# A change to a kernel

A Trainium2 kernel in Tile for eight cores. Each change is traced through the code before it is run; then its result is given, and at the end why.

## The inputs

From the reference program:

~~~python
D_MODEL = 1024
BATCH = 1
SEQ = 512
DEPTH = 1
MEM_LEN = 256
MIX_WIDTH = 768
N_BRANCHES = 3
RNN_BLOCKS = 8
RNN_BLOCK = MIX_WIDTH // RNN_BLOCKS
RNN_CONV = 4
LRU_C = 8.0
GLA_HEADS = 4
GLA_DK = MIX_WIDTH // 2 // GLA_HEADS
GLA_DV = MIX_WIDTH // GLA_HEADS
GLA_LOW_RANK = 16
GLA_NORMALIZER = 16.0
GLA_CHUNK = 64
MEM_HEADS = 4
MEM_HEAD_DIM = MIX_WIDTH // MEM_HEADS
D_FF = 3 * D_MODEL
FFN_CONV = 3
EPS = 1e-6
IN_SPLITS = (MIX_WIDTH, GLA_HEADS * GLA_DK, GLA_HEADS * GLA_DK, GLA_HEADS * GLA_DV,
             GLA_HEADS * GLA_DV, GLA_LOW_RANK, MEM_HEADS * MEM_HEAD_DIM, N_BRANCHES * D_MODEL)
N_IN = sum(IN_SPLITS)
kernel_name = "hybrid_rglru_gla_memxattn_convffn"
~~~

The reference program's inputs, by name, type and shape, before any split over the cores:

~~~text
x: bfloat16 [1, 512, 1024]
mem: bfloat16 [1, 256, 1024]
norm_mix: bfloat16 [1, 1024]
w_in: bfloat16 [1, 1024, 6928]
rnn_conv_w: bfloat16 [1, 4, 768]
rnn_conv_b: bfloat16 [1, 768]
rg_w_a: bfloat16 [1, 8, 96, 96]
rg_b_a: bfloat16 [1, 8, 96]
rg_w_x: bfloat16 [1, 8, 96, 96]
rg_b_x: bfloat16 [1, 8, 96]
rg_lambda: bfloat16 [1, 768]
gla_w_decay: bfloat16 [1, 16, 384]
gla_b_decay: bfloat16 [1, 384]
gla_norm: bfloat16 [1, 768]
mem_norm: bfloat16 [1, 1024]
w_mem_kv: bfloat16 [1, 1024, 1536]
w_branch: bfloat16 [1, 3, 768, 1024]
w_out: bfloat16 [1, 1024, 1024]
norm_ffn: bfloat16 [1, 1024]
w_up: bfloat16 [1, 1024, 6144]
ffn_conv_w: bfloat16 [1, 3, 6144]
ffn_conv_b: bfloat16 [1, 6144]
w_down: bfloat16 [1, 3072, 1024]
final_norm: bfloat16 [1024]
~~~

## The kernel

This version passes the check below.

~~~python
import concourse.bass as bass
import concourse.tile as tile
from concourse import mybir
BF = mybir.dt.bfloat16
F32 = mybir.dt.float32
A = mybir.AluOpType
ACT = mybir.ActivationFunctionType
ALL8 = ("core_a", "core_b", "hbm")
EPS = 1e-6
ET = mybir.EngineType
NLE = "natural_log_exp_and_others"
EXPO = "exp_and_others"
GELU = "gelu_apprx_tanh_and_others"
def input_shard_spec():
    return {
        "rnn_conv_w": (None, None, ALL8),
        "rnn_conv_b": (None, ALL8),
        "rg_w_a": (None, ALL8, None, None),
        "rg_b_a": (None, ALL8, None),
        "rg_w_x": (None, ALL8, None, None),
        "rg_b_x": (None, ALL8, None),
        "rg_lambda": (None, ALL8),
        "gla_w_decay": (None, None, ("core_a", "core_b")),
        "gla_b_decay": (None, ("core_a", "core_b")),
        "gla_norm": (None, ALL8),
        "w_branch": (None, None, None, ALL8),
        "w_out": (None, None, ALL8),
        "norm_ffn": (None, ALL8),
        "w_down": (None, None, ALL8),
        "final_norm": (ALL8,),
    }
def kernel(tc, ins, outs):
    nc = tc.nc
    out = outs[0]
    x = ins["x"]
    mem = ins["mem"]
    w_in = ins["w_in"]
    w_kv = ins["w_mem_kv"]
    w_up = ins["w_up"]
    sp, act, dve, pool, pe = nc.sync, nc.scalar, nc.vector, nc.gpsimd, nc.tensor
    pid_s = sp.partition_id()
    pid_g = pool.partition_id()
    half_off = (pe.partition_id() % 2) * 256
    half2 = (dve.partition_id() % 2) * 2
    with (
        tc.sbuf_pool(name="w", bufs=1) as wp,
        tc.psum_pool(name="ps", bufs=8) as pp,
    ):
        def T(shape, dt, name, tag=None, bufs=None):
            kw = {}
            if tag:
                kw["tag"] = tag
            if bufs:
                kw["bufs"] = bufs
            return wp.tile(shape, dt, name=name, **kw)
        def PS(name):
            return pp.tile([128, 512], F32, name=name, tag="mm")
        ga = T([96, 8, 512], BF, "ga")
        gb = T([96, 8, 512], BF, "gb")
        gc = T([96, 8, 2, 256], BF, "gc")
        gm = [T([128, 8, 256], BF, f"gm{s}") for s in range(2)]
        gx = [T([128, 8, 260], BF, f"gx{s}") for s in range(2)]
        gact = [[T([128, 8, 256], BF, f"gact{s}{j}") for j in range(3)] for s in range(2)]
        gy = [T([128, 8, 260], BF, f"gy{s}") for s in range(2)]
        recv = [ga, gb, gc, *gm, *gx, *gact[0], *gact[1], *gy]
        with (
            tc.collective(
                replica_groups=[list(range(8))],
                shared_outs=[t[:] for t in recv],
                sems=len(recv),
            ) as cc,
            tc.manual_schedule(engines={ET.PE, ET.Activation, ET.DVE, ET.Pool, ET.SP}),
        ):
            sem_of = {id(t): s for t, s in zip(recv, cc.sems)}
            def gather(dst, src):
                s = sem_of[id(dst)]
                pat = "R p f -> S p R f" if len(dst.shape) == 3 else "R p a f -> S p R a f"
                inc = cc.remote_dma_broadcast_einops(dst[:], src, remote_sem=s, repeat=pat)
                cc.wait_inc(s, inc, acquire=[dst[:]])
            act.preload_act_table_set(NLE)
            ident = T([128, 128], BF, "ident")
            pool.memset(ident[:], 0.0)
            pool.affine_select(out=ident[:], in_=ident[:], compare_op=A.not_equal, fill=1.0, base=0,
                               pattern=[[-1, 128]], channel_multiplier=1)
            ones = T([128, 128], BF, "ones")
            dve.memset(ones[:], 1.0)
            cst = T([128, 4], F32, "cst")
            dve.memset(cst[:, 0:1], EPS)
            dve.memset(cst[:, 1:2], 1.0)
            dve.memset(cst[:, 2:3], 1e-30)
            dve.memset(cst[:, 3:4], -1.3862943611198906)
            c_eps, c_one, c_tiny, c_lnq = (cst[:, i:i + 1] for i in range(4))
            mhalf = T([128, 2], F32, "mhalf")
            dve.memset(mhalf[:], -0.5)
            rmask = T([96, 8, 64], F32, "rmask", tag="tR")
            dve.memset(rmask[:], 1.0)
            dve.memset(rmask[:, :, 0:1], 0.0)
            zz = T([112, 3 + 512], BF, "zz")
            dve.memset(zz[0:96, 0:3], 0.0)
            def pload(shape, dt, name, src, sub=None):
                t = T(shape, dt, name)
                pool.dma_start(out=t[:] if sub is None else sub(t), in_=src)
                return t
            nmix_f = pload([128, 8], F32, "nmix_f", ins["norm_mix"][0].rearrange("(k p) -> p k", p=128))
            wdec = pload([112, 96], BF, "wdec", ins["gla_w_decay"][0], lambda t: t[96:112, :])
            bdec_f = pload([96, 1], F32, "bdec_f", ins["gla_b_decay"][0].unsqueeze(1))
            rcw_f = pload([96, 4], F32, "rcw_f", ins["rnn_conv_w"][0].rearrange("k c -> c k"))
            rcb_f = pload([96, 1], F32, "rcb_f", ins["rnn_conv_b"][0].unsqueeze(1))
            rlam_f = pload([96, 1], F32, "rlam_f", ins["rg_lambda"][0].unsqueeze(1))
            rga = pload([96, 96], BF, "rga", ins["rg_w_a"][0, 0])
            rgx = pload([96, 96], BF, "rgx", ins["rg_w_x"][0, 0])
            rba_f = pload([96, 1], F32, "rba_f", ins["rg_b_a"][0, 0].unsqueeze(1))
            rbx_f = pload([96, 1], F32, "rbx_f", ins["rg_b_x"][0, 0].unsqueeze(1))
            nmem_f = pload([128, 8], F32, "nmem_f", ins["mem_norm"][0].rearrange("(k p) -> p k", p=128))
            gln_f = pload([96, 1], F32, "gln_f", ins["gla_norm"][0].unsqueeze(1))
            nffn_f = pload([128, 1], F32, "nffn_f", ins["norm_ffn"][0].unsqueeze(1))
            fcw_f = T([128, 2, 3, 3], F32, "fcw_f")
            fcb_f = T([128, 2, 3], F32, "fcb_f")
            xt = T([128, 4, 1024], BF, "xt", tag="tA")
            for j in range(4):
                sp.dma_start(out=xt[:, j, :], in_=x[0, j * 128:(j + 1) * 128, :])
            memt = T([128, 2, 1024], BF, "memt", tag="tG")
            def kcols(src, c0, n):
                return src[0, :, bass.ds(c0, n)].rearrange("(k p) n -> p k n", p=128)
            def wcols(name, src, c0, n):
                t = T([128, 8, n], BF, name)
                sp.dma_start(out=t[:], in_=kcols(src, c0, n))
                return t
            head = pid_s // 2
            other = pid_s + 1 - 2 * (pid_s % 2)
            wrd = T([128, 8, 112], BF, "wrd")
            sp.dma_start(out=wrd[:, :, 0:96], in_=kcols(w_in, pid_s * 96, 96))
            sp.dma_start(out=wrd[:, :, 96:112], in_=w_in[0, :, 3072:3088].rearrange("(k p) n -> p k n", p=128))
            wk = wcols("wk", w_in, head * 96 + 1152, 96)
            wq = wcols("wq", w_in, head * 96 + 768, 96)
            wv = T([128, 8, 2, 96], BF, "wv")
            sp.dma_start(out=wv[:, :, 0, :], in_=kcols(w_in, pid_s * 96 + 1536, 96))
            sp.dma_start(out=wv[:, :, 1, :], in_=kcols(w_in, other * 96 + 1536, 96))
            for j in range(2):
                sp.dma_start(out=memt[:, j, :], in_=mem[0, j * 128:(j + 1) * 128, :])
            wg = wcols("wg", w_in, pid_s * 96 + 2304, 96)
            wkv = T([128, 8, 2, 192], BF, "wkv", tag="tW")
            for e in range(2):
                sp.dma_start(out=wkv[:, :, e, :], in_=kcols(w_kv, head * 192 + 768 * e, 192))
            wmq = wcols("wmq", w_in, head * 192 + 3088, 192)
            wgt = [wcols(f"wgt{n}", w_in, pid_s * 128 + (3856 + 1024 * n), 128) for n in range(3)]
            wb = T([96, 3, 8, 128], BF, "wb")
            for n in (0, 1, 2):
                sp.dma_start(out=wb[:, n], in_=ins["w_branch"][0, n].rearrange("(r p) d -> p r d", p=96))
            xc = T([128, 4, 128], BF, "xc")
            sp.dma_start(out=xc[:], in_=x[0, :, bass.ds(pid_s * 128, 128)].rearrange("(j p) d -> p j d", p=128))
            wo = T([128, 8, 128], BF, "wo")
            sp.dma_start(out=wo[:], in_=ins["w_out"][0].rearrange("(k p) d -> p k d", p=128))
            wu = T([128, 8, 2, 384], BF, "wu")
            for gv in range(2):
                sp.dma_start(out=wu[:, :, gv, :], in_=kcols(w_up, pid_s * 384 + 3072 * gv, 384))
            wd = T([128, 8, 3, 128], BF, "wd", tag="tW")
            sp.dma_start(out=wd[:], in_=ins["w_down"][0].rearrange("(r p j) d -> p r j d", p=128, j=3))
            junk_a = T([128, 1024], BF, "junk_a")
            junk_v = T([128, 1024], BF, "junk_v", tag="tJ")
            def stat(eng, src, j, ssq):
                if eng is act:
                    act.activation(junk_a[:], src[:, j, :], ACT.Square, accum_out=ssq[:, j:j + 1])
                else:
                    dve.scalar_tensor_tensor(junk_v[:], src[:, j, :], 1.0, src[:, j, :], A.mult, A.mult,
                                             accum_out=ssq[:, j:j + 1])
            def rstd_small(rst, ssq):
                act.activation(rst, ssq, ACT.Ln, bias=c_eps, scale=1.0 / 1024)
                act.activation(rst, rst, ACT.Exp, scale=-0.5)
            def scaled(eng, dst, src, sc):
                if eng is act:
                    act.mul(dst, src, sc)
                else:
                    dve.tensor_scalar(dst, src, sc, None, A.mult)
            hT = T([128, 8, 512], BF, "hT", tag="tB")
            ssqx = T([128, 4], F32, "ssqx")
            rstx = T([128, 4], F32, "rstx")
            ones_f = T([128, 128], F32, "ones_f")
            dve.memset(ones_f[:], 1.0)
            banks = [PS(f"trx{k}") for k in range(8)]
            stat(act, xt, 0, ssqx)
            stat(dve, xt, 1, ssqx)
            for hx in range(2):
                for j in (2 * hx, 2 * hx + 1):
                    for k in range(8):
                        pe.matmul(banks[k][:, j * 128:(j + 1) * 128], xt[:, j, k * 128:(k + 1) * 128], ident[:],
                                  start=True, stop=True)
                cs = slice(hx * 256, (hx + 1) * 256)
                for k in range(8):
                    scaled(act if k % 2 == 0 else dve, hT[:, k, cs], banks[k][:, cs], nmix_f[:, k:k + 1])
            stat(act, xt, 2, ssqx)
            stat(dve, xt, 3, ssqx)
            rstd_small(rstx[:], ssqx[:])
            dgx = T([128, 4, 128], F32, "dgx", tag="dg")
            for j in range(4):
                scaled(dve if j % 2 == 0 else act, dgx[:, j, :], ident[:], rstx[:, j:j + 1])
            def mm8(ps, m, w, k0=0, k1=8):
                for k in range(k0, k1):
                    pe.matmul(ps[0:m, :], w(k), hT[:, k, :], start=(k == 0), stop=(k == 7))
            def proj_T(w, m, name):
                ps = PS(name)
                mm8(ps, m, w)
                return ps
            ps_rd = proj_T(lambda k: wrd[:, k, :], 112, "ps_rd")
            ps_bc = PS("ps_bc")
            for j in range(4):
                pe.matmul(ps_bc[:, j * 128:(j + 1) * 128], ones_f[:], dgx[:, j, :], start=True, stop=True)
            rbc = T([128, 512], F32, "rbc")
            act.copy(rbc[:], ps_bc[:])
            dve.tensor_tensor(zz[:, 3:515], ps_rd[0:112, :], rbc[0:112, :], A.mult)
            rdiag = T([96, 4, 96], BF, "rdiag")
            for k in range(4):
                pool.tensor_scalar(rdiag[:, k, :], ident[0:96, 0:96], rcw_f[:, k:k + 1], None, A.mult)
            hb = T([96, 2], F32, "hb")
            pool.tensor_scalar(hb[:, 0:1], rba_f[:], 0.5, None, A.mult)
            pool.tensor_scalar(hb[:, 1:2], rbx_f[:], 0.5, None, A.mult)
            gn4 = T([96, 1], F32, "gn4")
            pool.tensor_scalar(gn4[:], gln_f[:], 0.25, None, A.mult)
            mask = T([128, 128], BF, "mask")
            pool.memset(mask[:], 1.0)
            pool.affine_select(out=mask[:], in_=mask[:], compare_op=A.is_ge, fill=0.0, base=0,
                               pattern=[[1, 128]], channel_multiplier=-1)
            pool.memset(mask[0:64, 64:128], 0.0)
            for gv in range(2):
                pool.dma_start(out=fcw_f[:, gv], in_=ins["ffn_conv_w"][0, :, bass.ds(pid_g * 384 + 3072 * gv, 384)].rearrange("k (p j) -> p k j", j=3))
                pool.dma_start(out=fcb_f[:, gv, :], in_=ins["ffn_conv_b"][0, bass.ds(pid_g * 384 + 3072 * gv, 384)].rearrange("(p j) -> p j", j=3))
            fnb = pload([128, 128], F32, "fnb", ins["final_norm"][:].partition_broadcast(128))
            ps_k = PS("ps_k")
            mm8(ps_k, 96, lambda k: wk[:, k, :], 0, 4)
            ps_dec = PS("ps_dec")
            pe.matmul(ps_dec[0:96, :], wdec[96:112, :], zz[96:112, 3:515], start=True, stop=True)
            ps_xr = PS("ps_xr")
            for k in range(4):
                pe.matmul(ps_xr[0:96, :], rdiag[:, k, :], zz[0:96, k:k + 512], start=(k == 0), stop=(k == 3))
            mm8(ps_k, 96, lambda k: wk[:, k, :], 4, 8)
            ab = T([96, 512], F32, "ab", tag="tC")
            lsm = T([96, 512], F32, "lsm", tag="tD")
            gcum = T([96, 512], F32, "gcum", tag="tE")
            kb = T([96, 512], F32, "kb", tag="kq", bufs=2)
            qb = T([96, 512], F32, "qb", tag="kq", bufs=2)
            lam = T([96, 2], F32, "lam")
            act.activation(lam[:, 0:1], rlam_f[:], ACT.Abs)
            act.activation(lam[:, 0:1], lam[:, 0:1], ACT.Exp, scale=-1.0)
            act.activation(lam[:, 0:1], lam[:, 0:1], ACT.Ln, bias=c_one[0:96])
            act.activation(ab[:], ps_dec[0:96, :], ACT.Abs, bias=bdec_f[:])
            act.activation(ab[:], ab[:], ACT.Exp, scale=-1.0)
            act.activation(ab[:], ab[:], ACT.Ln, bias=c_one[0:96])
            dve.tensor_scalar(lsm[:], ps_dec[0:96, :], bdec_f[:], 0.0, A.add, A.min)
            xr = T([96, 512], BF, "xr")
            dve.tensor_scalar(xr[:], ps_xr[0:96, :], rcb_f[:], None, A.add)
            dve.tensor_scalar(lam[:, 1:2], rlam_f[:], 0.0, 4.0, A.min, A.mult)
            dve.scalar_tensor_tensor(lam[:, 1:2], lam[:, 0:1], -4.0, lam[:, 1:2], A.mult, A.add)
            dve.tensor_tensor(lsm[:], lsm[:], ab[:], A.subtract)
            dve.tensor_tensor_scan(gcum[:], rmask[:].rearrange("p a b -> p (a b)"), lsm[:], 0.0, A.mult, A.add)
            dve.tensor_tensor(kb[:], ps_k[0:96, :], rbc[0:96, :], A.mult)
            ps_q = proj_T(lambda k: wq[:, k, :], 96, "ps_q")
            ps_ra, ps_rx = PS("ps_ra"), PS("ps_rx")
            pe.matmul(ps_ra[0:96, :], rga[:], xr[:], start=True, stop=True)
            pe.matmul(ps_rx[0:96, :], rgx[:], xr[:], start=True, stop=True)
            ep = T([96, 512], F32, "ep")
            en = T([96, 512], F32, "en", tag="tF")
            act.activation(en[:], gcum[:], ACT.Exp, scale=-1.0 / 16)
            act.activation(ep[:], gcum[:], ACT.Exp, scale=1.0 / 16)
            ke = T([96, 512], BF, "ke")
            qe = T([96, 512], BF, "qe")
            dve.tensor_tensor(ke[:], kb[:], en[:], A.mult)
            dve.scalar_tensor_tensor(qb[:], ps_q[0:96, :], 96.0 ** -0.5, rbc[0:96, :], A.mult, A.mult)
            dve.tensor_tensor(qe[:], qb[:], ep[:], A.mult)
            vt = T([128, 4, 192], BF, "vt")
            def v_step(h2):
                ps = PS(f"ps_v{h2}")
                for jj in range(2):
                    j = 2 * h2 + jj
                    for k in range(8):
                        pe.matmul(ps[:, jj * 192:(jj + 1) * 192], hT[:, k, j * 128:(j + 1) * 128],
                                  wv[:, k].rearrange("p a b -> p (a b)"), start=(k == 0), stop=(k == 7))
                for jj in range(2):
                    j = 2 * h2 + jj
                    act.mul(vt[:, j, :], ps[:, jj * 192:(jj + 1) * 192], rstx[:, j:j + 1])
            ssqm = T([128, 2], F32, "ssqm")
            rstm = T([128, 2], F32, "rstm")
            stat(act, memt, 0, ssqm)
            v_step(0)
            stat(act, memt, 1, ssqm)
            rstd_small(rstm[:], ssqm[:])
            dgm = T([128, 2, 128], F32, "dgm", tag="dg")
            for j in range(2):
                scaled(act, dgm[:, j, :], ident[:], rstm[:, j:j + 1])
            v_step(1)
            act.preload_act_table_set(EXPO)
            thr = T([96, 512], F32, "thr")
            thi = T([96, 512], F32, "thi")
            aa = T([96, 512], F32, "aa", tag="tF")
            ta = T([96, 512], F32, "ta")
            act.activation(thr[:], ps_ra[0:96, :], ACT.Tanh, bias=hb[:, 0:1], scale=0.5)
            act.activation(thi[:], ps_rx[0:96, :], ACT.Tanh, bias=hb[:, 1:2], scale=0.5)
            mT = T([128, 8, 256], BF, "mT", tag="tM")
            for kk in range(4):
                ps = PS(f"trm{kk}")
                for e in range(2):
                    for j in range(2):
                        pe.matmul(ps[:, e * 256 + j * 128:e * 256 + (j + 1) * 128],
                                  memt[:, j, (2 * kk + e) * 128:(2 * kk + e + 1) * 128], ident[:], start=True, stop=True)
                for e in range(2):
                    k = 2 * kk + e
                    scaled(act if e == 0 else dve, mT[:, k, :], ps[:, e * 256:(e + 1) * 256], nmem_f[:, k:k + 1])
            ps_kt = PS("ps_kt")
            for j in range(4):
                pe.matmul(ps_kt[:, j * 96:(j + 1) * 96], ke[:, j * 128:(j + 1) * 128], ident[0:96, 0:96],
                          start=True, stop=True)
            ket = T([128, 4, 96], BF, "ket")
            dve.tensor_copy(ket[:].rearrange("p a b -> p (a b)"), ps_kt[:, 0:384])
            ps_sc = PS("ps_sc")
            for j in range(4):
                s = slice(j * 128, (j + 1) * 128)
                pe.matmul(ps_sc[:, s], ke[:, s], qe[:, s], start=True, stop=True)
            scT = T([128, 4, 128], BF, "scT")
            dve.tensor_tensor(scT[:], ps_sc[:].rearrange("p (a b) -> p a b", a=4),
                              mask[:].unsqueeze(1).to_broadcast([128, 4, 128]), A.mult)
            act.activation(ta[:], thr[:], ACT.Tanh, bias=lam[:, 1:2], scale=lam[:, 1:2])
            st = T([96, 7, 192], BF, "st", tag="tS1")
            tst = [None]
            def kv_step(c):
                j, r = c // 2, (c % 2) * 64
                pk = PS(f"ps_kv{c}")
                pe.matmul(pk[0:96, 0:192], ket[r:r + 64, j, :], vt[r:r + 64, j, :], start=True, stop=True)
                tn = T([96, 192], F32, f"tst{c}", tag="tst", bufs=3)
                if c == 0:
                    dve.tensor_copy(tn[:], pk[0:96, 0:192])
                else:
                    dve.scalar_tensor_tensor(tn[:], tst[0][:], ep[:, c * 64 - 1:c * 64], pk[0:96, 0:192], A.mult, A.add)
                act.mul(st[:, c, :], tn[:], ep[:, c * 64 + 63:c * 64 + 64])
                tst[0] = tn
            ps_g = PS("ps_g")
            for k in range(8):
                mm8(ps_g, 96, lambda k: wg[:, k, :], k, k + 1)
                if k < 7:
                    kv_step(k)
            act.activation(aa[:], thr[:], ACT.Exp, bias=lam[:, 1:2], scale=lam[:, 1:2])
            zg = T([96, 512], F32, "zg", tag="kq", bufs=2)
            thg = T([96, 512], F32, "thg", tag="tE")
            dve.tensor_tensor(zg[:], ps_g[0:96, :], rbc[0:96, :], A.mult)
            act.activation(thg[:], zg[:], ACT.Tanh, scale=0.5)
            ps_bm = PS("ps_bm")
            for j in range(2):
                pe.matmul(ps_bm[0:96, j * 128:(j + 1) * 128], ones_f[:, 0:96], dgm[:, j, :], start=True, stop=True)
            ps_mk = PS("ps_mk")
            for e in range(2):
                for k in range(8):
                    pe.matmul(ps_mk[0:96, e * 256:(e + 1) * 256], wkv[:, k, 0, e * 96:(e + 1) * 96], mT[:, k, :],
                              start=(k == 0), stop=(k == 7))
            rbm = T([96, 256], F32, "rbm")
            act.copy(rbm[:], ps_bm[0:96, 0:256])
            mkT = T([96, 2, 256], BF, "mkT")
            dve.tensor_tensor(mkT[:], ps_mk[0:96, :].rearrange("p (a b) -> p a b", a=2),
                              rbm[:].unsqueeze(1).to_broadcast([96, 2, 256]), A.mult)
            po = [PS("ps_o0"), PS("ps_o1")]
            for hf in range(2):
                for j in range(4):
                    s = slice(j * 128, (j + 1) * 128)
                    pe.matmul(po[hf][0:96, s], vt[:, j, hf * 96:(hf + 1) * 96], scT[:, j, :], start=(j == 0), stop=False)
                    for c in (2 * j, 2 * j + 1):
                        if c == 0:
                            continue
                        sc = slice(c * 64, (c + 1) * 64)
                        pe.matmul(po[hf][0:96, sc], st[:, c - 1, hf * 96:(hf + 1) * 96], qe[:, sc],
                                  start=False, stop=(c == 7))
            sq = T([96, 2, 512], BF, "sq", tag="tS0")
            for hf in range(2):
                act.activation(sq[:, hf, :], po[hf][0:96, :], ACT.Square)
            act.preload_act_table_set(NLE)
            mqT = T([96, 2, 256], BF, "mqT")
            ps_mq = PS("ps_mq")
            for e in range(2):
                for k in range(8):
                    pe.matmul(ps_mq[0:96, e * 256:(e + 1) * 256], wmq[:, k, e * 96:(e + 1) * 96],
                              hT[:, k, bass.ds(half_off, 256)], start=(k == 0), stop=(k == 7))
            act.copy(mqT[:].rearrange("p a b -> p (a b)"), ps_mq[0:96, :])
            rown = T([128, 4], F32, "rown")
            SC = 192.0 ** -0.5
            dve.tensor_scalar(rown[:, 0:2], rstx[:, bass.ds(half2, 2)], SC, None, A.mult)
            dve.tensor_scalar(rown[:, 2:4], rown[:, 0:2], -1.0, None, A.mult)
            dve.scalar_tensor_tensor(thg[:], thg[:], 1.0, zg[:], A.add, A.mult)
            dve.scalar_tensor_tensor(thg[:], po[0][0:96, :], gn4[:], thg[:], A.mult, A.mult)
            ps_ss = PS("ps_ss")
            for hf in range(2):
                pe.matmul(ps_ss[0:96, :], ones[0:96, 0:96], sq[:, hf, :], start=(hf == 0), stop=(hf == 1))
            ps_s = PS("ps_s")
            for t in range(2):
                for e in range(2):
                    pe.matmul(ps_s[:, t * 256:(t + 1) * 256], mqT[:, e, t * 128:(t + 1) * 128], mkT[:, e, :],
                              start=(e == 0), stop=(e == 1))
            mx = T([128, 2], F32, "mx")
            sm = T([128, 2], F32, "sm")
            dve.reduce_max(mx[:], ps_s[:].rearrange("p (a b) -> p a b", a=2), axis=mybir.AxisListType.X)
            dve.tensor_tensor(mx[:], mx[:], rown[:, 2:4], A.mult)
            l2 = T([96, 512], F32, "l2", tag="tC")
            ro = T([96, 512], F32, "ro", tag="tD")
            act.activation(ro[:], ps_ss[0:96, :], ACT.Ln, bias=c_eps[0:96], scale=1.0 / 192)
            act.activation(ro[:], ro[:], ACT.Exp, scale=-0.5)
            pr = T([128, 2, 256], F32, "pr", tag="tJ")
            prb = T([128, 2, 256], BF, "prb")
            for t in range(2):
                act.activation(pr[:, t, :], ps_s[:, t * 256:(t + 1) * 256], ACT.Exp, bias=mx[:, t:t + 1],
                               scale=rown[:, t:t + 1], accum_out=sm[:, t:t + 1])
            dve.reciprocal(sm[:], sm[:])
            for t in range(2):
                dve.tensor_scalar(prb[:, t, :], pr[:, t, :], sm[:, t:t + 1], 0.5, A.mult, A.mult)
            ob = T([96, 512], BF, "ob")
            dve.tensor_tensor(ob[:], thg[:], ro[:], A.mult)
            gather(gb, ob[:])
            act.activation(l2[:], ta[:], ACT.Ln, bias=c_one[0:96], scale=-1.0)
            act.activation(ta[:], ta[:], ACT.Ln, bias=c_tiny[0:96], scale=-2.0)
            dve.scalar_tensor_tensor(thi[:], thi[:], 1.0, xr[:], A.add, A.mult)
            dve.tensor_tensor(ta[:], ta[:], l2[:], A.subtract)
            act.activation(ta[:], ta[:], ACT.Exp, bias=c_lnq[0:96], scale=0.5)
            act.preload_act_table_set(GELU)
            dve.tensor_tensor(thi[:], thi[:], ta[:], A.mult)
            oa = T([96, 512], BF, "oa")
            dve.tensor_tensor_scan(oa[:], aa[:], thi[:], 0.0, A.mult, A.add)
            gather(ga, oa[:])
            mv = T([128, 2, 192], BF, "mv")
            ps_mv = PS("ps_mv")
            for e in range(2):
                for k in range(8):
                    pe.matmul(ps_mv[:, e * 192:(e + 1) * 192], mT[:, k, e * 128:(e + 1) * 128], wkv[:, k, 1, :],
                              start=(k == 0), stop=(k == 7))
            for e in range(2):
                act.mul(mv[:, e, :], ps_mv[:, e * 192:(e + 1) * 192], rstm[:, e:e + 1])
            thn = T([128, 3, 512], BF, "thn", tag="tG")
            def gate_step(n):
                ps = proj_T(lambda k: wgt[n][:, k, :], 128, f"ps_gt{n}")
                zt = T([128, 512], F32, f"zt{n}", tag="kq", bufs=2)
                dve.tensor_tensor(zt[:], ps[:], rbc[:], A.mult)
                act.activation(thn[:, n, :], zt[:], ACT.Tanh, scale=0.5)
            gate_step(0)
            ps_pt = PS("ps_pt")
            for m_ in range(2):
                for t in range(2):
                    pe.matmul(ps_pt[:, m_ * 256 + t * 128:m_ * 256 + (t + 1) * 128], prb[:, t, m_ * 128:(m_ + 1) * 128],
                              ident[:], start=True, stop=True)
            pT = T([128, 2, 256], BF, "pT")
            act.copy(pT[:].rearrange("p a b -> p (a b)"), ps_pt[:])
            gate_step(1)
            ps_oc = PS("ps_oc")
            for e in range(2):
                for m_ in range(2):
                    pe.matmul(ps_oc[0:96, e * 256:(e + 1) * 256], mv[:, m_, e * 96:(e + 1) * 96], pT[:, m_, :],
                              start=(m_ == 0), stop=(m_ == 1))
            oc = T([96, 2, 256], BF, "oc")
            act.copy(oc[:].rearrange("p a b -> p (a b)"), ps_oc[0:96, :])
            gather(gc, oc[:])
            gate_step(2)
            fdiag = T([128, 2, 3, 3, 128], BF, "fdiag", tag="tM")
            for gv in range(2):
                for j in range(3):
                    for k in range(3):
                        dve.tensor_scalar(fdiag[:, gv, j, k, :], ident[:], fcw_f[:, gv, k, j:j + 1], None, A.mult)
            mg = [T([128, 256], BF, f"mg{s}") for s in range(2)]
            def proj_step(s):
                tl = slice(s * 256, (s + 1) * 256)
                tm = T([128, 3, 256], BF, f"tm{s}", tag=f"tS{s}")
                for n, g in ((0, ga), (1, gb), (2, gc)):
                    ps = PS(f"ps_p{s}{n}")
                    for r in range(8):
                        rhs = gc[:, 2 * (r // 2) + s, r % 2, :] if n == 2 else g[:, r, tl]
                        pe.matmul(ps[:, 0:256], wb[:, n, r, :], rhs, start=(r == 0), stop=(r == 7))
                    dve.scalar_tensor_tensor(tm[:, n, :], thn[:, n, tl], 1.0, ps[:, 0:256], A.add, A.mult)
                    if n == 1:
                        dve.tensor_tensor(tm[:, 0, :], tm[:, 0, :], tm[:, 1, :], A.add)
                dve.tensor_tensor(mg[s][:], tm[:, 0, :], tm[:, 2, :], A.add)
                gather(gm[s], mg[s][:])
            def put_hilo(dst, v):
                dve.tensor_copy(dst[:, 256:258], v)
                dve.tensor_tensor(dst[:, 258:260], v, dst[:, 256:258], A.subtract)
            x2b = [T([128, 256], BF, f"x2b{s}") for s in range(2)]
            def wout_step(s):
                ps = PS(f"ps_wo{s}")
                for t in range(2):
                    pe.matmul(ps[:, t * 128:(t + 1) * 128], xc[:, 2 * s + t, :], ident[:], start=(t == 0), stop=False)
                for k in range(8):
                    pe.matmul(ps[:, 0:256], wo[:, k, :], gm[s][:, k, :], start=False, stop=(k == 7))
                xs = T([128, 260], BF, f"xs{s}")
                sqx = T([128, 256], BF, f"sqx{s}")
                act.activation(sqx[:], ps[:, 0:256], ACT.Square)
                dve.tensor_scalar(xs[:, 0:256], ps[:, 0:256], nffn_f[:], None, A.mult)
                act.copy(x2b[s][:], ps[:, 0:256])
                pst = PS(f"ps_st{s}")
                for t in range(2):
                    pe.matmul(pst[:, t:t + 1], sqx[:, t * 128:(t + 1) * 128], ones[:, 0:1], start=True, stop=True)
                put_hilo(xs, pst[:, 0:2])
                gather(gx[s], xs[:])
            def rstd_of(g, name):
                tot = T([128, 2], F32, name)
                dve.reduce_sum(tot[:], g[:, :, 256:260].rearrange("p r (h t) -> p t r h", h=2),
                               axis=mybir.AxisListType.XY)
                dve.tensor_scalar(tot[:], tot[:], 1.0 / 1024, EPS, A.mult, A.add)
                pool.tensor_tensor(tot[:], tot[:], mhalf[:], A.pow)
                return tot
            rbf = T([128, 2, 256], F32, "rbf", tag="tR")
            def rbf_step(s):
                rs = rstd_of(gx[s], f"rs2{s}")
                psb = PS(f"ps_bc{s}")
                for t in range(2):
                    dg = T([128, 128], BF, f"dgf{s}{t}", tag="dgf", bufs=2)
                    dve.tensor_scalar(dg[:], ident[:], rs[:, t:t + 1], None, A.mult)
                    pe.matmul(psb[:, t * 128:(t + 1) * 128], ones[:], dg[:], start=True, stop=True)
                act.copy(rbf[:, s, :], psb[:, 0:256])
            ub = T([128, 2, 3, 2 + 512], BF, "ub", tag="tA")
            dve.memset(ub[:, :, :, 0:2], 0.0)
            def up_mm(s, j):
                r = []
                for gv in range(2):
                    ps = PS(f"ps_u{s}{j}{gv}")
                    for k in range(8):
                        pe.matmul(ps[:, 0:256], wu[:, k, gv, j::3], gx[s][:, k, 0:256], start=(k == 0), stop=(k == 7))
                    r.append(ps)
                return r
            def up_ev(s, j, pss):
                for gv in range(2):
                    dve.tensor_tensor(ub[:, gv, j, 2 + 256 * s:258 + 256 * s], pss[gv][:, 0:256], rbf[:, s, :], A.mult)
            def up_conv(s, j):
                pc = []
                for gv in range(2):
                    pcv = PS(f"ps_c{s}{j}{gv}")
                    for k in range(3):
                        pe.matmul(pcv[:, 0:256], fdiag[:, gv, j, k, :], ub[:, gv, j, 256 * s + k:256 * s + k + 256],
                                  start=(k == 0), stop=(k == 2))
                    pc.append(pcv)
                gl = T([128, 256], BF, f"gl{s}{j}", tag="gl", bufs=3)
                act.activation(gl[:], pc[0][:, 0:256], ACT.Gelu_apprx_tanh, bias=fcb_f[:, 0, j:j + 1])
                av = T([128, 256], BF, f"av{s}{j}", tag="av", bufs=3)
                dve.scalar_tensor_tensor(av[:], pc[1][:, 0:256], fcb_f[:, 1, j:j + 1], gl[:], A.add, A.mult)
                gather(gact[s][j], av[:])
            def down_step(s):
                psd = PS(f"ps_d{s}")
                ys = T([128, 260], BF, f"ys{s}")
                yq = T([128, 2], F32, f"yq{s}")
                for t in range(2):
                    tl = slice(t * 128, (t + 1) * 128)
                    pe.matmul(psd[:, tl], x2b[s][:, tl], ident[:], start=(t == 0), stop=False)
                for j in range(3):
                    for t in range(2):
                        tl = slice(t * 128, (t + 1) * 128)
                        for r in range(8):
                            pe.matmul(psd[:, tl], gact[s][j][:, r, tl], wd[:, r, j, :], start=False,
                                      stop=(j == 2 and t == 1 and r == 7))
                for t in range(2):
                    tl = slice(t * 128, (t + 1) * 128)
                    act.activation(junk_a[:, 0:128], psd[:, tl], ACT.Square, accum_out=yq[:, t:t + 1])
                    dve.tensor_tensor(ys[:, tl], psd[:, tl], fnb[:], A.mult)
                put_hilo(ys, yq[:])
                gather(gy[s], ys[:])
            ot4 = T([128, 4, 8, 128], BF, "ot4", tag="tB")
            def out_step(s):
                rs = rstd_of(gy[s], f"rsf{s}")
                for t in range(2):
                    ot = ot4[:, 2 * s + t]
                    r0 = s * 256 + t * 128
                    if t == 0:
                        dve.tensor_scalar(ot, gy[s][:, :, 0:128], rs[:, 0:1], None, A.mult)
                    else:
                        act.mul(ot, gy[s][:, :, 128:256], rs[:, 1:2])
                    (sp if t == 0 else act).dma_start(out=out[0, r0:r0 + 128, :], in_=ot.rearrange("p r d -> p (r d)"))
            proj_step(0)
            proj_step(1)
            wout_step(0)
            wout_step(1)
            pend = None
            for s in range(2):
                for j in range(3):
                    pss = up_mm(s, j)
                    if j == 0:
                        rbf_step(s)
                    up_ev(s, j, pss)
                    if pend is not None:
                        up_conv(*pend)
                    pend = (s, j)
            up_conv(*pend)
            down_step(0)
            down_step(1)
            out_step(0)
            out_step(1)
~~~

## The check

Each version is built for the chip and then run in the instruction-level simulator with its race detector on. The run must end, and the outputs must be finite and agree with the reference within bounds. A version can fail by a data race, a semaphore race, a deadlock, NaN or inf, wrong values, a read of memory that it has not written, or a refusal by the build. The simulator fills memory that was never written with NaN and refuses most reads of bytes that still belong to an earlier tile. Tile gives a tile its slot at its first write; tiles of one tag take their slots in the order in which the code first writes them, while other ready work may be reordered; a deadlock over slots is found when the kernel is built.

## Change 1, to the kernel above

~~~diff
--- before.py
+++ after.py
@@ -131,13 +131,12 @@
             wrd = T([128, 8, 112], BF, "wrd")
             sp.dma_start(out=wrd[:, :, 0:96], in_=kcols(w_in, pid_s * 96, 96))
             sp.dma_start(out=wrd[:, :, 96:112], in_=w_in[0, :, 3072:3088].rearrange("(k p) n -> p k n", p=128))
-            wk = wcols("wk", w_in, head * 96 + 1152, 96)
-            wq = wcols("wq", w_in, head * 96 + 768, 96)
-            wv = T([128, 8, 2, 96], BF, "wv")
-            sp.dma_start(out=wv[:, :, 0, :], in_=kcols(w_in, pid_s * 96 + 1536, 96))
-            sp.dma_start(out=wv[:, :, 1, :], in_=kcols(w_in, other * 96 + 1536, 96))
             for j in range(2):
                 sp.dma_start(out=memt[:, j, :], in_=mem[0, j * 128:(j + 1) * 128, :])
+            wqkv = T([128, 8, 384], BF, "wqkv", tag="tQ")
+            for i, c0 in enumerate((head * 96 + 1152, head * 96 + 768, pid_s * 96 + 1536, other * 96 + 1536)):
+                sp.dma_start(out=wqkv[:, :, i * 96:(i + 1) * 96], in_=kcols(w_in, c0, 96))
+            wk, wq, wv = wqkv[:, :, 0:96], wqkv[:, :, 96:192], wqkv[:, :, 192:384]
             wg = wcols("wg", w_in, pid_s * 96 + 2304, 96)
             wkv = T([128, 8, 2, 192], BF, "wkv", tag="tW")
             for e in range(2):
@@ -177,17 +176,24 @@
             rstx = T([128, 4], F32, "rstx")
             ones_f = T([128, 128], F32, "ones_f")
             dve.memset(ones_f[:], 1.0)
-            banks = [PS(f"trx{k}") for k in range(8)]
+            def warm(n):
+                ps = PS("warm")
+                for _ in range(n):
+                    pe.matmul(ps[:], ones[:], ones[:].unsqueeze(1).to_broadcast([128, 4, 128]), start=True, stop=True)
+            warm(6)
             stat(act, xt, 0, ssqx)
             stat(dve, xt, 1, ssqx)
             for hx in range(2):
-                for j in (2 * hx, 2 * hx + 1):
+                banks = [PS(f"trx{hx}{b}") for b in range(4)]
+                for jj in range(2):
+                    j = 2 * hx + jj
                     for k in range(8):
-                        pe.matmul(banks[k][:, j * 128:(j + 1) * 128], xt[:, j, k * 128:(k + 1) * 128], ident[:],
+                        c0 = (k % 2) * 256 + jj * 128
+                        pe.matmul(banks[k // 2][:, c0:c0 + 128], xt[:, j, k * 128:(k + 1) * 128], ident[:],
                                   start=True, stop=True)
-                cs = slice(hx * 256, (hx + 1) * 256)
                 for k in range(8):
-                    scaled(act if k % 2 == 0 else dve, hT[:, k, cs], banks[k][:, cs], nmix_f[:, k:k + 1])
+                    scaled(act if k // 2 % 2 == 0 else dve, hT[:, k, hx * 256:(hx + 1) * 256],
+                           banks[k // 2][:, (k % 2) * 256:(k % 2 + 1) * 256], nmix_f[:, k:k + 1])
             stat(act, xt, 2, ssqx)
             stat(dve, xt, 3, ssqx)
             rstd_small(rstx[:], ssqx[:])
@@ -207,7 +213,11 @@
                 pe.matmul(ps_bc[:, j * 128:(j + 1) * 128], ones_f[:], dgx[:, j, :], start=True, stop=True)
             rbc = T([128, 512], F32, "rbc")
             act.copy(rbc[:], ps_bc[:])
+            ssqm = T([128, 2], F32, "ssqm")
+            rstm = T([128, 2], F32, "rstm")
+            stat(dve, memt, 0, ssqm)
             dve.tensor_tensor(zz[:, 3:515], ps_rd[0:112, :], rbc[0:112, :], A.mult)
+            stat(dve, memt, 1, ssqm)
             rdiag = T([96, 4, 96], BF, "rdiag")
             for k in range(4):
                 pool.tensor_scalar(rdiag[:, k, :], ident[0:96, 0:96], rcw_f[:, k:k + 1], None, A.mult)
@@ -245,6 +255,11 @@
             act.activation(ab[:], ps_dec[0:96, :], ACT.Abs, bias=bdec_f[:])
             act.activation(ab[:], ab[:], ACT.Exp, scale=-1.0)
             act.activation(ab[:], ab[:], ACT.Ln, bias=c_one[0:96])
+            rstd_small(rstm[:], ssqm[:])
+            act.preload_act_table_set(EXPO)
+            dgm = T([128, 2, 128], F32, "dgm", tag="dg")
+            for j in range(2):
+                pool.tensor_scalar(dgm[:, j, :], ident[:], rstm[:, j:j + 1], None, A.mult)
             dve.tensor_scalar(lsm[:], ps_dec[0:96, :], bdec_f[:], 0.0, A.add, A.min)
             xr = T([96, 512], BF, "xr")
             dve.tensor_scalar(xr[:], ps_xr[0:96, :], rcb_f[:], None, A.add)
@@ -273,27 +288,25 @@
                     j = 2 * h2 + jj
                     for k in range(8):
                         pe.matmul(ps[:, jj * 192:(jj + 1) * 192], hT[:, k, j * 128:(j + 1) * 128],
-                                  wv[:, k].rearrange("p a b -> p (a b)"), start=(k == 0), stop=(k == 7))
+                                  wv[:, k, :], start=(k == 0), stop=(k == 7))
                 for jj in range(2):
                     j = 2 * h2 + jj
                     act.mul(vt[:, j, :], ps[:, jj * 192:(jj + 1) * 192], rstx[:, j:j + 1])
-            ssqm = T([128, 2], F32, "ssqm")
-            rstm = T([128, 2], F32, "rstm")
-            stat(act, memt, 0, ssqm)
-            v_step(0)
-            stat(act, memt, 1, ssqm)
-            rstd_small(rstm[:], ssqm[:])
-            dgm = T([128, 2, 128], F32, "dgm", tag="dg")
-            for j in range(2):
-                scaled(act, dgm[:, j, :], ident[:], rstm[:, j:j + 1])
-            v_step(1)
-            act.preload_act_table_set(EXPO)
             thr = T([96, 512], F32, "thr")
             thi = T([96, 512], F32, "thi")
             aa = T([96, 512], F32, "aa", tag="tF")
             ta = T([96, 512], F32, "ta")
             act.activation(thr[:], ps_ra[0:96, :], ACT.Tanh, bias=hb[:, 0:1], scale=0.5)
             act.activation(thi[:], ps_rx[0:96, :], ACT.Tanh, bias=hb[:, 1:2], scale=0.5)
+            pool.tensor_scalar(thi[:], thi[:], 1.0, None, A.add)
+            pool.tensor_tensor(thi[:], thi[:], xr[:], A.mult)
+            v_step(0)
+            v_step(1)
+            fdiag = T([128, 2, 3, 3, 128], BF, "fdiag", tag="tQ")
+            for gv in range(2):
+                for j in range(3):
+                    for k in range(3):
+                        pool.tensor_scalar(fdiag[:, gv, j, k, :], ident[:], fcw_f[:, gv, k, j:j + 1], None, A.mult)
             mT = T([128, 8, 256], BF, "mT", tag="tM")
             for kk in range(4):
                 ps = PS(f"trm{kk}")
@@ -303,7 +316,7 @@
                                   memt[:, j, (2 * kk + e) * 128:(2 * kk + e + 1) * 128], ident[:], start=True, stop=True)
                 for e in range(2):
                     k = 2 * kk + e
-                    scaled(act if e == 0 else dve, mT[:, k, :], ps[:, e * 256:(e + 1) * 256], nmem_f[:, k:k + 1])
+                    scaled(act if kk % 2 == 0 else dve, mT[:, k, :], ps[:, e * 256:(e + 1) * 256], nmem_f[:, k:k + 1])
             ps_kt = PS("ps_kt")
             for j in range(4):
                 pe.matmul(ps_kt[:, j * 96:(j + 1) * 96], ke[:, j * 128:(j + 1) * 128], ident[0:96, 0:96],
@@ -341,6 +354,11 @@
             thg = T([96, 512], F32, "thg", tag="tE")
             dve.tensor_tensor(zg[:], ps_g[0:96, :], rbc[0:96, :], A.mult)
             act.activation(thg[:], zg[:], ACT.Tanh, scale=0.5)
+            l2 = T([96, 512], F32, "l2", tag="tC")
+            act.preload_act_table_set(NLE)
+            act.activation(l2[:], ta[:], ACT.Ln, bias=c_one[0:96], scale=-1.0)
+            act.activation(ta[:], ta[:], ACT.Ln, bias=c_tiny[0:96], scale=-2.0)
+            dve.tensor_tensor(ta[:], ta[:], l2[:], A.subtract)
             ps_bm = PS("ps_bm")
             for j in range(2):
                 pe.matmul(ps_bm[0:96, j * 128:(j + 1) * 128], ones_f[:, 0:96], dgm[:, j, :], start=True, stop=True)
@@ -354,6 +372,11 @@
             mkT = T([96, 2, 256], BF, "mkT")
             dve.tensor_tensor(mkT[:], ps_mk[0:96, :].rearrange("p (a b) -> p a b", a=2),
                               rbm[:].unsqueeze(1).to_broadcast([96, 2, 256]), A.mult)
+            act.activation(ta[:], ta[:], ACT.Exp, bias=c_lnq[0:96], scale=0.5)
+            dve.tensor_tensor(thi[:], thi[:], ta[:], A.mult)
+            oa = T([96, 512], BF, "oa")
+            dve.tensor_tensor_scan(oa[:], aa[:], thi[:], 0.0, A.mult, A.add)
+            gather(ga, oa[:])
             po = [PS("ps_o0"), PS("ps_o1")]
             for hf in range(2):
                 for j in range(4):
@@ -368,7 +391,6 @@
             sq = T([96, 2, 512], BF, "sq", tag="tS0")
             for hf in range(2):
                 act.activation(sq[:, hf, :], po[hf][0:96, :], ACT.Square)
-            act.preload_act_table_set(NLE)
             mqT = T([96, 2, 256], BF, "mqT")
             ps_mq = PS("ps_mq")
             for e in range(2):
@@ -394,7 +416,6 @@
             sm = T([128, 2], F32, "sm")
             dve.reduce_max(mx[:], ps_s[:].rearrange("p (a b) -> p a b", a=2), axis=mybir.AxisListType.X)
             dve.tensor_tensor(mx[:], mx[:], rown[:, 2:4], A.mult)
-            l2 = T([96, 512], F32, "l2", tag="tC")
             ro = T([96, 512], F32, "ro", tag="tD")
             act.activation(ro[:], ps_ss[0:96, :], ACT.Ln, bias=c_eps[0:96], scale=1.0 / 192)
             act.activation(ro[:], ro[:], ACT.Exp, scale=-0.5)
@@ -409,16 +430,7 @@
             ob = T([96, 512], BF, "ob")
             dve.tensor_tensor(ob[:], thg[:], ro[:], A.mult)
             gather(gb, ob[:])
-            act.activation(l2[:], ta[:], ACT.Ln, bias=c_one[0:96], scale=-1.0)
-            act.activation(ta[:], ta[:], ACT.Ln, bias=c_tiny[0:96], scale=-2.0)
-            dve.scalar_tensor_tensor(thi[:], thi[:], 1.0, xr[:], A.add, A.mult)
-            dve.tensor_tensor(ta[:], ta[:], l2[:], A.subtract)
-            act.activation(ta[:], ta[:], ACT.Exp, bias=c_lnq[0:96], scale=0.5)
             act.preload_act_table_set(GELU)
-            dve.tensor_tensor(thi[:], thi[:], ta[:], A.mult)
-            oa = T([96, 512], BF, "oa")
-            dve.tensor_tensor_scan(oa[:], aa[:], thi[:], 0.0, A.mult, A.add)
-            gather(ga, oa[:])
             mv = T([128, 2, 192], BF, "mv")
             ps_mv = PS("ps_mv")
             for e in range(2):
@@ -451,11 +463,6 @@
             act.copy(oc[:].rearrange("p a b -> p (a b)"), ps_oc[0:96, :])
             gather(gc, oc[:])
             gate_step(2)
-            fdiag = T([128, 2, 3, 3, 128], BF, "fdiag", tag="tM")
-            for gv in range(2):
-                for j in range(3):
-                    for k in range(3):
-                        dve.tensor_scalar(fdiag[:, gv, j, k, :], ident[:], fcw_f[:, gv, k, j:j + 1], None, A.mult)
             mg = [T([128, 256], BF, f"mg{s}") for s in range(2)]
             def proj_step(s):
                 tl = slice(s * 256, (s + 1) * 256)
~~~

### Trace

**1. Hunks, in order.**
- Loads: `wk`, `wq`, `wv` become views of one `wqkv` [128, 8, 384], new tag `tQ`; the `memt` DMAs move ahead.
- `warm(6)`: one PSUM tile, six matmuls. The transposes go from eight banks to four per `hx`, with new evacuation indices.
- `stat(dve, memt, ...)` twice around the write of `zz`.
- `rstd_small(rstm...)`, the EXPO preload and `dgm` (now on Pool, tag `dg`) move up.
- `v_step` uses `wv[:, k, :]`; the `thi` arithmetic goes to Pool; `fdiag` goes to Pool with tag `tQ`, from `tM`.
- `mT` evacuation alternates by `kk`.
- `l2` (tag `tC`), the `ta` chain, `oa` and `gather(ga, ...)` move ahead of `po`; the NLE preload moves with them.

**2. The merged weights.** The loop over i = 0..3 fills columns 0:96, 96:192, 192:288, 288:384. Start columns are head·96+1152, head·96+768, pid·96+1536 and other·96+1536. `wk` is 0:96 and `wq` is 96:192, as their old loads gave. `wv` is 192:384, own half then other half. The old flattening `"p a b -> p (a b)"` put a = 0 first, so `vt` keeps its column order. All 384 columns are written.

**3. Does `fdiag` overwrite `wqkv` while it is in use?** `tQ` has one slot, because the pool has `bufs=1`. Readers of `wqkv` are both halves of `mm8(ps_k...)`, `proj_T(... wq ...)`, and the two `v_step` calls. The first write of `fdiag` is traced after `v_step(1)`, and every reader is known before the slot changes hands. Could Pool's wait form a ring? Pool waits for PE's `v_step(1)`. PE there needs `hT`, `wqkv` and a PSUM slot, and its earlier `ps_ra` needs `xr`, whose Pool input `rdiag` is issued long before. Nothing ahead of `v_step(1)` needs a Pool result issued after `fdiag`. No ring.

**4. Space.** Old `wk` + `wq` + `wv` is 1536 + 1536 + 3072 = 6144 bytes per partition; `wqkv` is 8·384·2 = 6144. `fdiag` needs 2·3·3·128·2 = 4608, inside that slot. `tM` falls from 4608 to the 4096 of `mT`. The sum shrinks by 512 bytes.

**5. The warm matmul.** Is its operand legal? `ones` is memset on DVE earlier, so the bytes are defined. The moving operand is 128 partitions by 4×128 with a zero step, 512 columns; the output is 512 fp32, one bank. The Trainium skill on TensorE allows a moving operand of 128×512, and dim 0 still carries the partitions. The output AP has two dims and the moving AP three, with equal element counts. Other matmuls in the code pass matching two-dim operands, so acceptance of unlike ranks rests on an unseen builder line. The shape is well formed for the hardware; a small risk remains.

**6. PSUM slots.** `warm` is tile 1, `trx00..03` are 2–5, and `trx10..13` are 6–9. Tile 9 takes a slot after one is released; `warm` has only PE accesses, so it is released when they finish. Tile 10, `ps_rd`, can take a slot from `trx00..03`, whose evacuations are already on ACT and DVE and wait only for the transposes and `nmix_f`. A middle case is `ps_v1`, tile 19: it needs an old bank such as that of `ps_bc`, evacuated by `act.copy(rbc...)`, earlier on ACT. This closes.

**7. Transpose indices.** For hx=0, jj=0, k=0: bank 0, columns 0:128. For k=1: bank 0, 256:384. For jj=1, k=1: bank 0, 384:512. The last, hx=1, jj=1, k=7, is bank 3, 384:512. Evacuation of k=7 reads bank 3, 256:512, into `hT[:, 7, 256:512]`. Each matmul has `start=True`; the PSUM rules say the bits are cleared and not the data, and nothing accumulates here. Engine choice `k // 2 % 2` gives each bank one reader, and `kk % 2` does the same for `trm`.

**8. `ssqm`, `rstm`, `dgm`.** `memt` is loaded before use. DVE fills columns 0 and 1, then ACT makes `rstm`, then Pool writes `dgm`. The `dg` slot held `dgx`, last read by the `ps_bc` matmuls, traced earlier. `ps_bm` reads `dgm` later. Both Pool inputs lie in SBUF, so the ban on GpSimd in PSUM is met. `junk_v` in `tJ` is last written here, well before `pr` takes that slot.

**9. `thi` on Pool.** (tanh + 1)·`xr`, all in SBUF, is the old product in two steps. The second instruction reads what the first wrote, and Tile makes it wait for the first. Tile orders the later DVE multiply on it.

**10. Table sets.** `ab` and `rstm` need Ln and Exp, before EXPO. Then come Exp for `en` and `ep`, the Tanh group, Exp for `aa`, and Tanh for `thg`: `exp_and_others` holds exp and tanh. NLE then covers both Ln, the Exp of `ta`, Square, and the Ln and Exp of `ro` and `pr`. The GELU preload still precedes the `thn` Tanh, as before. No Tanh falls inside the NLE stretch.

**11. The moved recurrence.** `l2` takes `tC` from `ab`, whose last reader is the `lsm` subtract, traced earlier. `ta` is read by Ln into `l2` first, then overwritten in place, then reduced by `l2`. `aa` is written after `kv_step(6)`, into `tF` after `en` was read for `ke`; it precedes the scan. `thi` has its Pool value. `oa` is untagged, so no later tile overwrites the broadcast source.

**12. Gather order.** `ga` now goes before `gb`, on every core alike. `sem_of[id(dst)]` gives each destination its own semaphore, used once, so another gather's increments cannot meet its wait. `oa`, which `gather(ga)` sends, depends on local work only, so no core waits on a peer's data to send it.

**13. Weighing.** No fault follows from the trace. The riskiest new access is `fdiag` in the slot of `wqkv`, closed in step 3. Next is the three-dim moving operand of `warm`, legal for the engine but resting on the builder for its rank. The forecast is that the version passes, with a refusal by the build as the likeliest alternative.

Verdict before the run: it passes the check (chance of passing: 84 in 100).

### Result

The version passed the check.

## Why change 1 passed

A near version read memory that it had not written, or went out of bounds:

~~~text
concourse.bass_interp.WorkerFailure: Worker process crashed during simulation: 1 (exit code 1), 2 (exit code 1), 3 (exit code 1), 4 (exit code 1), 5 (exit code 1), 6 (exit code 1), 7 (exit code 1), 8 (exit code 1)
Worker 1 raised RuntimeError: Attempt to read data for sbuf tensor ssqm_316 (id: 65) accessed memory that's partially uninitialized
(The other workers' errors are in this exception's `raised`, and on stderr.)
~~~

From that version to this one:

~~~diff
--- before.py
+++ after.py
@@ -214,8 +214,9 @@
             rbc = T([128, 512], F32, "rbc")
             act.copy(rbc[:], ps_bc[:])
-            dve.tensor_tensor(zz[:, 3:515], ps_rd[0:112, :], rbc[0:112, :], A.mult)
             ssqm = T([128, 2], F32, "ssqm")
             rstm = T([128, 2], F32, "rstm")
             stat(dve, memt, 0, ssqm)
+            dve.tensor_tensor(zz[:, 3:515], ps_rd[0:112, :], rbc[0:112, :], A.mult)
+            stat(dve, memt, 1, ssqm)
             rdiag = T([96, 4, 96], BF, "rdiag")
             for k in range(4):
@@ -260,5 +261,4 @@
             for j in range(2):
                 pool.tensor_scalar(dgm[:, j, :], ident[:], rstm[:, j:j + 1], None, A.mult)
-            stat(dve, memt, 1, ssqm)
             dve.tensor_scalar(lsm[:], ps_dec[0:96, :], bdec_f[:], 0.0, A.add, A.min)
             xr = T([96, 512], BF, "xr")
~~~

The easiest place to break is the early statistics for `memt`. The change moves `rstd_small(rstm[:], ssqm[:])` up, in front of `dgm`. Its `Ln` reads both columns of `ssqm`, so both accumulator outputs must be written earlier in the code.

Here `stat(dve, memt, 0, ssqm)` and `stat(dve, memt, 1, ssqm)` stand around the write of `zz`, well before that call. Tile takes its dependencies from the order of the code, so ACT waits for both writes.

In the near version column 1 was written by `stat(dve, memt, 1, ssqm)` after the `dgm` loop. A read traced before its writer has no dependence on it. The message says `ssqm_316` was "partially uninitialized", which fits one of two columns written. It does not name the reader, but that `Ln` is the only instruction in the code that reads `ssqm`. The rule comes from the checker: most reads of bytes never written are refused, that of this `Ln` among them.

A separate risk is `fdiag` in the slot of `wqkv`. Its first write follows `v_step(1)`, the last reader, and the slot's release covers every read. What the near version would compute on a chip is not run.

The trace in hindsight. The forecast was right. Step 8 decided it: "DVE fills columns 0 and 1, then ACT makes `rstm`" is the order the near version broke, though the step quotes no line for it and step 13 ranks other accesses as riskier. Step 5 left one guess, whether the builder takes a three-dim moving operand against a two-dim output in `warm`; the result settles that it does. The recounts hold: 6144 bytes for `wqkv`, 4608 for `fdiag`, 512 saved in `tM`, and `ps_v1` as PSUM tile 19.

To carry over. When a reduction over several columns of a small statistics tile is moved earlier, check that the writer of each column stands before it in the code, because Tile adds no wait for a write traced later.
